# A change to a kernel

A Trainium2 kernel in raw Bass. Each change is traced through the code before it is run; then its result is given, and at the end why.

## The inputs

From the reference program:

~~~python
D_MODEL = 1024
BATCH = 1
SEQ = 256
DEPTH = 2
HEAD_DIM = 64
RET_HEADS = (3 * D_MODEL // 8) // HEAD_DIM
MOBA_HEADS = (3 * D_MODEL // 8) // HEAD_DIM
CONV_GROUPS = (D_MODEL // 4) // HEAD_DIM
RET_WIDTH = RET_HEADS * HEAD_DIM
MOBA_WIDTH = MOBA_HEADS * HEAD_DIM
CONV_WIDTH = CONV_GROUPS * HEAD_DIM
MIX_WIDTH = RET_WIDTH + MOBA_WIDTH + CONV_WIDTH
IN_WIDTH = 4 * RET_WIDTH + 3 * MOBA_WIDTH + 2 * CONV_WIDTH
D_FF = ((8 * D_MODEL // 3 + 255) // 256) * 256
RET_CHUNK = 256
RET_ROT_BASE = 10000.0
MOBA_BLOCK = 256
MOBA_TOPK = 3
MOBA_QBLOCK = 128
ROPE_THETA = 500000.0
ROPE_DIMS = HEAD_DIM // 4
CONV_KERNEL = 31
FFN_RES_WEIGHT = 0.5
EPS = 1e-6
PAD_MULT = 256
ROPE_DIM = HEAD_DIM // 4
Q_BLOCK = 128
NEG_INF = -1e30
RMS_EPS = 1e-6
NSA_HEADS = 4
NSA_CMP_LEN = 32
NSA_CMP_STRIDE = 16
NSA_CMP_HIDDEN = 128
NSA_SEL_LEN = 64
NSA_SEL_TOPK = 16
NSA_WINDOW = 512
NSA_FORCE_SCORE = 1e4
DIL_PATTERNS = ((128, 1), (512, 4), (2048, 16))
DIL_HEADS_PER_GROUP = 2
def setup_inputs(seed=0):
    out = dict(first_inputs(seed))
    for name, value in second_inputs(seed + 1).items():
        if name != "x":
            out[name + "_2"] = value
    return out
def setup_inputs(seed=0):
    import zlib
    import numpy as np
    out = dict(_drawn_inputs(seed))
    spreads = {}
    factors = {'ffn1_norm': 3.795,
     'conv_b': 2.842,
     'conv_ln_g': 5.642,
     'conv_ln_b': 6.081,
     'ffn2_norm': 5.314,
     'final_norm': 2.775,
     'norm_g_2': 3.057,
     'nsa_cmp_pe_2': 7.726}
    for name, (base, spread) in spreads.items():
        noise = np.random.default_rng([zlib.crc32(name.encode()), seed]).standard_normal(out[name].shape)
        drawn = base * np.exp(spread * noise) if base else spread * noise
        out[name] = jnp.asarray(drawn.astype(out[name].dtype))
    for name, factor in factors.items():
        out[name] = (out[name] * factor).astype(out[name].dtype)
    return out
~~~

## The kernel

This version passes the check below. Parts that the changes do not touch are left out, as marked.

~~~python
import concourse.bass as bass
from concourse import mybir
import numpy as np
from contextlib import ExitStack
F32 = mybir.dt.float32
F32R = mybir.dt.float32r
I32 = mybir.dt.int32
ALU = mybir.AluOpType
ACT = mybir.ActivationFunctionType
AX = mybir.AxisListType
P = 128
D = 1024
FF = 2816
S = 256
NEG = -1e30
EPS = 1e-6
# ... lines 17 to 19 left out
    at, out = 0, {}
# ... lines 21 to 24 left out
def constants():
# ... lines 26 to 72 left out
    c[:, cols["phalf"][0]] = -0.5
    c[:, cols["phalf"][0] + 1] = np.pi / 2
    return c
NR = 4
NH = 6
FFN_DEPTH, MIX_DEPTH = (3, 0), (4, 1)
TAIL = 3
# ... lines 80 to 85 stand in the diff
           for i in (range(4, 6) if gate else range(4))]
SUBS = ["f1", "m", "f2"] * 2 + ["F1", "M", "F2"] * 2
WO_TILES = ((3, 4), (5, 0), (6, 7), (1, 2))
WO_SEQ = ((0, 1), (0, 0), (1, 0), (1, 1), (2, 0), (3, 0), (2, 1), (3, 1))
# ... lines 90 to 96 left out
class Weights:
    def __init__(self, A):
        self.A, self.units, self.ada_at = A, [], 0
        ada = [0] * 3 + ADA_BY
        for si, kind in enumerate(SUBS):
# ... lines 102 to 107 left out
            elif kind in ("F1", "F2"):
                b = int(kind[1]) - 1
                W = A["ffn_w_in_2"][l, b]
# ... lines 111 to 124 left out
        self.landed, sums = [], [0] * NR
# ... lines 126 to 128 left out
    def gemm(self, label, W, K, *cols):
        w = sum(n for _, n in cols)
        for k0 in range(0, K, 4):
            n, at, src = min(4, K - k0), 0, []
# ... lines 133 to 136 left out
    def ada(self, upto, a, b):
        n = upto - self.ada_at
        for m in range(n):
            q, half = divmod(self.ada_at, 2)
            s, i = ADA_SEQ[q]
            l, j = divmod(s, 3)
            W = self.A["ada_w_2"][l]
            self.units.insert(a + (b - a) * (2 * m + 1) // (2 * n) + m, dict(
                kind="a", label=None, nk=4, w=512, q=q, half=half,
                src=[(wview(W, 4 * half, 4, (6 * j + i) * 512, 512), 0, 512)]))
# ... lines 147 to 158 left out
    def mix1(self, l):
        A = self.A
        for n in ORDER1:
            self.gemm(n, A["w_in"][l], 8, L1CH[n])
        W = A["w_out"][l]
# ... lines 164 to 167 left out
    def mix2(self, l, ada):
        A = self.A
        W = A["mix_w_in_2"][l]
# ... lines 171 to 178 left out
        W = A["mix_w_out_2"][l]
        for two in (((0, 0, 4),), ((1, 0, 2), (0, 4, 2)), ((0, 6, 2), (1, 2, 2)), ((1, 4, 4),)):
# ... lines 181 to 186 left out
class Memory:
    def __init__(self, nc, ctx):
        self.nc, self.top, self.end = nc, (nc.sbuf_base + 63) // 64 * 64, 0
# ... lines 190 to 194 left out
        self.ident, self.ones, self.tri, self.phalf = C("ident"), C("ones"), C("tri"), C("phalf")
# ... lines 196 to 203 left out
        sb, at = self.sb, self.at
# ... lines 205 to 208 left out
        self.raw = [sb(f"raw{i}", [P, 2048]) for i in range(NR)]
        self.wh = [sb(f"wh{i}", [P, 1024], F32R) for i in range(NH)]
        self.wl = [sb(f"wl{i}", [P, 1024], F32R) for i in range(NH)]
# ... lines 212 to 219 left out
        self.gaB = [sb(f"gaB{i}", [P, D]) for i in range(2)]
# ... lines 221 to 224 left out
        self.ssq = sb("ssq", [P, 8])
        self.ms = sb("ms", [P, 8])
        self.rr = sb("rr", [P, 4])
# ... lines 228 to 233 left out
        self.xg = at("xg", [P, 2, D], F32, self.top)
# ... lines 235 to 237 left out
        self.junk = sb("junk", [P, 512])
# ... lines 239 to 282 left out
        self.rows1 = at("rows1", [P, 128], F32, rows)
# ... lines 284 to 291 left out
        self.two = [ctx.enter_context(nc.psum_tensor(n, [P, 1024], F32)) for n in ("ps01", "ps23", "s45", "ps67")]
        self.s45 = self.two[2]
        self.ps = [self.two[b // 2][:, 512 * (b % 2):512 * (b % 2) + 512] for b in range(8)]
# ... lines 295 to 302 left out
        self.end = max(self.end, self.top)
        return t
class Sem:
    def __init__(self, handle, engine):
        self.handle, self.engine, self.n, self.at = handle, engine, 0, {}
class Landed:
    def __init__(self, handle):
        self.handle, self.engine, self.n = handle, None, 0
class Signals:
    def __init__(self, sem):
        self.sub, self.turned, self.prod = (Sem(sem(n), "PE") for n in ("s_sub", "s_turned", "s_prod"))
        self.hi, self.act = (Sem(sem(n), "ACT") for n in ("s_hi", "s_act"))
# ... lines 315 to 320 stand in the diff
            Landed(sem(n)) for n in ("s_cst0", "s_cst", "s_rows1", "s_rows2", "s_misc", "s_foxb", "s_gain", "s_out"))
        self.w1 = [Landed(sem(f"s_w1{i}")) for i in range(2)]
class Quiet:
# ... lines 324 to 331 left out
class Order:
    engine = None
    def __init__(self, k, e, count):
# ... lines 335 to 337 left out
        self.sub_of, self.lo_at, self.later = {}, {}, []
        self.free = [None] * 8
        self.tbank, self.ring4 = 6, 0
        self.reduces, self.reduced, self.ada, self.to_split = [], -1, {}, []
        self.xr = {(t, h): (self.s.x[t], 16) for t in range(2) for h in range(2)}
        self.sq, self.junk, self.rr_at = {}, None, None
        self.x_hi, self.x_lo, self.v_at = {}, {}, {}
# ... lines 345 to 347 left out
        self.rt_free, self.gab_free, self.col_free = None, [None, None], [None, None, None]
        self.jobs, self.posts = [], []
        self.foxb_free, self.x_sum = None, None
# ... lines 351 to 356 stand in the diff
        return sem, (name, self.ids[name])
    def wait_ge(self, *events):
        for ev in events:
            if ev is None or self.count:
                continue
            sem, key = ev
            if sem.engine is None:
                value, at, who = key, key, sem
            else:
                (value, at), who = sem.at[key], sem.engine
            if self.seen.get(who, 0) < at:
                self.e.wait_ge(sem.handle, value)
                self.seen[who] = at
    def then_inc(self, ins, event):
        sem, key = event
        ins.then_inc(sem.handle, 1)
        self.place += 1
        if self.count:
            assert key not in sem.at, key
            sem.n += 1
            sem.at[key] = (sem.n, self.place)
    def take(self, label, lowered=True):
# ... lines 379 to 384 left out
        hs, nk, un = self.sub_of[j]
        assert un["label"] == label, (un["label"], label)
        return j, hs, nk, un["w"]
    def ahead(self, n=None, behind=None):
        n = self.depth[0] if n is None else n
        behind = self.depth[1] if behind is None else behind
        while self.wsub < self.taken + n and self.made < len(self.k.w.subs):
            w = self.wsub
            self.make()
            if len(self.later) > behind:
                self.lower()
            if self.wsub > w:
                self.split_sums()
        while len(self.later) > behind:
            self.lower()
    def make(self):
        subs = self.k.w.subs
        u, k0, nk = subs[self.made]
        un = self.k.w.units[u]
        self.made += 1
        last = k0 + nk == un["nk"]
# ... lines 406 to 415 left out
        for k in range(k0, k0 + nk):
            kk = 4 * un["half"] + k
# ... lines 418 to 434 left out
        j, u, k0, nk, w, last = self.later.pop(0)
# ... lines 436 to 475 left out
        self.free[b] = (self.s.vec, ("modsum", q)) if i in (2, 3) else done
# ... lines 477 to 491 left out
    def gemm_sub(self, label, banks, X, kpos, K, ready):
        j, hs, nk, w = self.take(label)
# ... lines 494 to 496 left out
    def sub(self, j, hs, nk, w, banks, X, kpos, K, ready):
# ... lines 498 to 505 left out
        self.free[b] = (self.s.vec, ("cols2", "cols3", "posf")[i])
# ... lines 507 to 516 left out
    def square(self, t, h):
        done = self.new(self.s.act, "sq")
        self.square_part(t, h, done)
        self.sq[t, h] = self.junk = done
# ... lines 521 to 525 left out
        self.rr_at = done
# ... lines 527 to 534 left out
    def prep_turn(self, h, bb):
        p = self.prep_new(h, bb)
        self.turn_x(h, p, range(2))
        return p
    def turn_x(self, h, p, rows):
        pass
    def prep_hi(self, p, nx):
        for k, b, tk in p:
            done = self.new(self.s.act, "xh")
            self.x_hi_plain(k, b, tk, nx, done)
            self.x_hi[k] = self.x_hi[k + 1] = done
    def x_hi_plain(self, k, b, tk, nx, done):
        pass
    def prep_lo(self, p, nx):
        for k, b, tk in p:
            done = self.new(self.s.vec, "xl")
            self.x_lo_plain(k, b, nx, self.x_hi[k], done)
            self.free[b] = self.x_lo[k] = self.x_lo[k + 1] = done
# ... lines 553 to 566 stand in the diff
        self.turn_x(0, p0, range(2))
        self.turn_x(1, p1, (1,))
        self.prep_hi(p0 + p1, nx)
        self.prep_lo(p0 + p1, nx)
        self.square(1, 1)
        self.row_scale()
    def normed(self, t, nx):
        if nx[0] == "mod":
            self.row_scale(t, 1)
# ... lines 576 to 582 stand in the diff
            summed, self.rr_at = self.new(self.s.vec, "ms"), self.new(self.s.pow, "rr")
            self.scale_two(t, summed, self.rr_at)
    def gain_x(self, n, t, h):
        self.xg_at[t, h] = self.new(self.s.vec, "xg")
        self.gain_x_part(n, t, h, self.xg_at[t, h])
        if t and h:
            self.gab_free[1 - n] = self.xg_at[t, h]
# ... lines 590 to 599 left out
    def last_norm(self, t):
        pass
# ... lines 602 to 609 left out
    def turn_scaled(self, s, t, at, two=False):
# ... lines 611 to 624 left out
        self.free[b] = (self.s.act if p < 2 else self.s.vec, ("v", s, t, p))
# ... lines 626 to 645 left out
    def skewed(self, label, banks):
        nx, add_1, late = self.half
# ... lines 648 to 650 left out
        b0, b1 = self.next_t(), self.next_t()
        two = nx[0] == "final"
# ... lines 653 to 710 left out
    def add_x(self, t, h, b, tok, ga, between=lambda: None):
        done = self.new(self.s.vec, "x")
        if isinstance(ga, tuple):
            gained = self.new(self.s.vec, "gained")
            self.gain_part(t, h, b, tok, ga[0], gained)
            tok = gained
            self.gab_free[ga[0] % 2] = gained
        between()
        self.add_part(t, h, b, tok, ga, done)
        self.free[b] = self.xr[t, h] = done
    def gain_part(self, t, h, b, tok, s, done):
        pass
    def add_part(self, t, h, b, tok, ga, done):
        pass
    def into_x(self, label, banks2, X, K, ready, ga, nx, hook, start=None, td=None):
        plain, turned, p = nx[0] == "plain", False, None
# ... lines 727 to 732 stand in the diff
                hook(h, k)
                if h == 1 and k == 4 and plain:
                    self.prep(0, nx)
                    turned = True
            if h == 0:
                b0 = b
                if isinstance(ga, tuple):
                    self.need_ada(ga[0], 6)
# ... lines 741 to 755 left out
        two = [self.take(label) for _ in range((K - k) // 2)]
        self.ahead(NH - TAIL if not plain else 3, 0)
        first, last = (self.s.prod, ("tail", two[0][0])), (self.s.sub, two[-1][0])
        self.x_sum = last
        self.tail(0, two, b[0], X, k, K, ready)
        if plain and not turned:
            p = self.prep_turn(0, {0: self.next_t()})
        self.add_x(0, 1, b[0], first, ga)
        if p:
            self.prep_hi(p, nx)
        if nx[0] == "final":
            self.gain_x(nx[1], 0, 1)
        self.square(0, 1)
        if nx[0] == "final" and nx[2] is not None:
# ... lines 770 to 776 stand in the diff
                self.prep_lo(p, nx)
            self.leave(nx, b0)
            return
        self.normed(0, nx)
        def add_1(between=lambda: None):
            self.add_x(1, 1, b[1], last, ga, between)
# ... lines 783 to 793 stand in the diff
        self.depth = FFN_DEPTH
        def banks():
            b = (ring[0] % 6, (ring[0] + 1) % 6)
            ring[0] += 2
            return b
        def whole(label, b):
            k = 0
            while k < 8:
                n, td = self.gemm_sub(label, b, self.k.X, k, 8, self.XW)
# ... lines 803 to 854 left out
    def gate(self, t, b, w, tg, rs, done):
# ... lines 856 to 867 left out
    def attention(self, groups, fill, last, short=False):
# ... lines 869 to 956 left out
        self.free[7] = group.done = tl
# ... lines 958 to 967 left out
        st.need, st.rdy, st.gate, st.vw = (), None, None, list(vw)
# ... lines 969 to 971 left out
    def post(self, f, lag=LAG):
        self.posts.append((self.taken + lag, f))
# ... lines 974 to 992 left out
        self.free[b] = tl
# ... lines 994 to 996 left out
    def turn_heads(self, z, nb, dst, after, scale=1.0):
        out = []
        for b0 in range(0, nb, 2):
# ... lines 1000 to 1025 left out
    def heads_out(self, dst, zi, after, scale=1.0):
# ... lines 1027 to 1058 left out
            def post():
                b = self.next_t()
                tk, tp = self.new(s.turned, "u"), self.new(s.act, "u")
                self.turn_u(b, u[1], tk, tp)
                self.zt_free[1] = tk
                self.free[b] = tp
                conv["tok"] = [tp, tp]
# ... lines 1066 to 1070 left out
                def post():
                    rdy[n] = self.heads_out(m.qk[n], zi, r)
# ... lines 1073 to 1127 left out
        normed = (s.act, ("normed", l))
# ... lines 1129 to 1144 left out
        last = [None]
# ... lines 1146 to 1222 left out
    def mix2(self, l, a, nx):
# ... lines 1224 to 1238 left out
        def n1_done(b, tk):
# ... lines 1240 to 1248 left out
            def post():
                rdy["qn"], tkq = self.turn_heads(lambda i, t: z[:, t, i * P:(i + 1) * P], 2, m.qn, [rdy["ro"]])
                self.zt_free[0] = tkq
                for j, b in enumerate((self.next_t(), 4, 5, self.next_t())):
                    tk, kdr[j] = self.new(s.turned, "kd"), self.new(s.act, "kd")
                    self.turn_kd(l, j, b, tk, kdr[j])
# ... lines 1255 to 1262 stand in the diff
                r = self.heads_in(b, tk, zi, rot, False)
                def post():
                    rdy[n] = self.heads_out(m.qk[n], zi, r)
                self.post(post)
# ... lines 1267 to 1274 left out
        def fv_done(b, tk):
# ... lines 1276 to 1282 left out
            def post():
                self.fox_sums(l, 6, self.zt_free[0])
                self.free[6] = (s.vec, ("fa", l, 2))
# ... lines 1286 to 1335 left out
        self.free[b] = (s.vec, ("vbd", l, 3))
# ... lines 1337 to 1346 left out
        self.free[6] = (s.act, ("cmppT", l))
# ... lines 1348 to 1408 left out
        banks = [(2 - last_b[0], 3 - last_b[0]), last_b, (4, 5)]
# ... lines 1410 to 1424 left out
        ready = lambda k: (yt[k // 2], None)
# ... lines 1426 to 1473 left out
        self.free[5], self.junk = (self.s.vec, "cols1"), (self.s.act, "tables")
# ... lines 1475 to 1489 left out
    def store(self, t):
        pass
    def stored(self):
        pass
class Tensor(Order):
    engine = "PE"
    def transpose(self, out, src):
# ... lines 1497 to 1504 stand in the diff
        self.wait_ge(self.free[b], (s.rows2, 112))
        if i == 0:
            self.then_inc(self.transpose(m.ps[b][:, 0:128], m.rows2[:, :]), (s.turned, "rows2"))
# ... lines 1508 to 1512 left out
    def sub(self, j, hs, nk, w, banks, X, kpos, K, ready):
        m, s, e = self.m, self.s, self.e
        for k in range(nk):
            kk = kpos + k
            hi, lo = m.wh[hs][:, k * w:(k + 1) * w], m.wl[hs][:, k * w:(k + 1) * w]
            x_hi, x_lo = ready(kk)
            for t in range(2):
                o = m.ps[banks[t]][:, 0:w]
                self.wait_ge(self.lo_at[j], x_hi, self.free[banks[t]] if kk == 0 else None)
# ... lines 1522 to 1528 stand in the diff
        o, kk = m.ps[b], k
        for j, hs, nk, w in two:
            for i in range(nk):
                hi, lo = m.wh[hs][:, i * w:(i + 1) * w], m.wl[hs][:, i * w:(i + 1) * w]
                x_hi, x_lo = ready(kk)
                self.wait_ge(self.lo_at[j], x_hi, x_lo, self.free[b] if kk == 0 else None)
                e.matmul(o, X[0](kk, t), hi, start=kk == 0, stop=False)
                e.matmul(o, X[0](kk, t), lo, start=False, stop=False)
                ins = e.matmul(o, X[1](kk, t), hi, start=False, stop=kk == K - 1)
                kk += 1
            if t:
# ... lines 1540 to 1545 stand in the diff
        e.matmul(m.ps[b], m.onesr[:, :], m.ach[:, :], start=True, stop=False)
        self.then_inc(e.matmul(m.ps[b], m.onesr[:, :], m.acl[:, :], start=False, stop=True), (s.prod, ("red", q)))
    def turn_mod(self, q, b):
        m, s = self.m, self.s
# ... lines 1550 to 1552 left out
        self.then_inc(ins, (s.prod, ("red", q)))
    def turn_x(self, h, p, rows):
        m = self.m
        for t in rows:
            for k, b, tk in p:
                self.wait_ge(self.xr[t, h], self.free[b])
# ... lines 1559 to 1573 left out
        m, e, X = self.m, self.e, self.k.X
        o = m.ps[b]
        self.wait_ge(self.free[b])
        for i, (j, hs, nk, w) in enumerate(js):
# ... lines 1578 to 1584 left out
    def first_wl(self, js, b, x, i):
        m, e, X = self.m, self.e, self.k.X
        j, hs, nk, w = js[i]
# ... lines 1588 to 1591 left out
    def first_lo(self, js, b, s, which, end):
        m, e, X = self.m, self.e, self.k.X
        for i in which:
            j, hs, nk, w = js[i]
# ... lines 1596 to 1600 left out
        m, s, e, X = self.m, self.s, self.e, self.k.X
        o = m.ps[b]
        self.wait_ge(self.free[b])
        for i, (j, hs, nk, w) in enumerate(js):
# ... lines 1605 to 1723 left out
        ins = e.matmul(m.ps[b][0:76, 128:256], m.lf12[:, 1, :], m.tri[:, 0:P], start=False, stop=True)
# ... lines 1725 to 1749 left out
        ins = e.matmul(m.ps[b][:, 64:128], m.ptT[0][:, 256:384], m.w2d[:, l, 2, :], start=True, stop=True)
        self.then_inc(ins, (s.prod, ("kv", l)))
    def cmp_scores(self, l, qn):
        m = self.m
        for h in (0, 2, 1, 3):
            lo, b = 64 * (h % 2), 4 + h % 2
# ... lines 1756 to 1760 left out
        self.then_inc(ins, (self.s.prod, ("cmps", l)))
    def cmp_turn_p(self, l):
# ... lines 1763 to 1765 left out
        self.then_inc(self.transpose(m.ps[6][:, P:S], m.pt[0][:, P:S]), (self.s.turned, ("cmpp", l)))
    def branch(self, j, hs, nk, kpos, banks, yb):
        m, s, e, X = self.m, self.s, self.e, self.k.branches
        for k in range(nk):
            kk = kpos + k
            bi, ki = BR[kk]
            kn = (2, 1, 3)[bi]
            hi, lo = m.wh[hs][:, k * 512:(k + 1) * 512], m.wl[hs][:, k * 512:(k + 1) * 512]
            for t in range(2):
                b, c = banks[bi][t], slice(t * P, (t + 1) * P)
                self.wait_ge(self.lo_at[j], yb[kk], self.free[b] if ki == 0 else None)
                e.matmul(m.ps[b], X[0][kk][:, c], hi, start=ki == 0, stop=False)
                e.matmul(m.ps[b], X[0][kk][:, c], lo, start=False, stop=False)
                ins = e.matmul(m.ps[b], X[1][kk][:, c], hi, start=False, stop=ki == kn - 1)
        self.then_inc(ins, (s.sub, j))
class Scalar(Order):
    engine = "ACT"
    def begin(self):
        k, m, s, e = self.k, self.m, self.s, self.e
# ... lines 1785 to 1790 stand in the diff
        m, s, e = self.m, self.s, self.e
        self.wait_ge((s.vec, "cols1"))
        self.then_inc(e.activation(m.condT[:, :], m.cols1[:, 96:104], ACT.Silu), (s.act, "condT"))
        self.wait_ge((s.vec, "angle"))
        e.activation(m.sin1[:, :, :], m.an[0][:, :, :], ACT.Sin)
        self.wait_ge((s.vec, "angabs"), (s.cst, 16))
        self.then_inc(e.activation(m.cos1[:, :, :], m.an[2][:, :, :], ACT.Sin, scale=-1.0, bias=m.phalf[:, 1:2]),
                      (s.act, "cos1"))
# ... lines 1799 to 1805 stand in the diff
        m, s = self.m, self.s
        self.wait_ge((s.vec, ("mac", q, 7)), (s.prod, ("red", q - 1)) if q else None)
        self.then_inc(self.e.activation(m.ach[:, :], m.acc[q % 2][:, :], ACT.Copy), (s.act, ("ach", q)))
    def keep_mod(self, q, s, i, b, done):
# ... lines 1810 to 1813 left out
        self.wait_ge((self.s.prod, ("red", q)), self.gab_free[s % 2])
        self.then_inc(self.e.activation(m.gaB[s % 2][:, o:o + 512], m.ps[b], ACT.Copy,
                                        scale=1.0 if s % 3 == 1 else 0.5), done)
    def square_part(self, t, h, done):
        m = self.m
        self.wait_ge(self.xr[t, h], self.junk)
        self.then_inc(self.e.activation(m.junk[:, :], m.x[:, t, h * 512:(h + 1) * 512], ACT.Square, scale=1.0 / 32,
                                        accum_out=m.ssq[:, 2 * h + t:2 * h + t + 1]), done)
    def square_g_part(self, t, h, done):
        m = self.m
        self.wait_ge(self.xg_at[t, h], self.junk)
        self.then_inc(self.e.activation(m.junk[:, :], m.xg[:, t, h * 512:(h + 1) * 512], ACT.Square, scale=1.0 / 32,
                                        accum_out=m.ssq[:, 4 + 2 * h + t:5 + 2 * h + t]), done)
# ... lines 1827 to 1837 stand in the diff
        for kk in range(2):
            ins = self.e.activation(m.xh[:, k + kk, :], m.ps[b][:, kk * 256:(kk + 1) * 256], ACT.Copy, scale=nx[1](k + kk))
        self.then_inc(ins, done)
    def shifted(self, out, s, k, ps):
        m = self.m
        return self.e.activation(out, ps, ACT.Identity, scale=m.Gc[s % 3][:, k:k + 1], bias=m.shc[s % 3][:, k:k + 1])
    def shifted_v_part(self, s, t, p, b, o, tk):
# ... lines 1845 to 1847 left out
        self.wait_ge(tk, self.ada[s][3])
# ... lines 1849 to 1851 left out
    def shifted_hi_part(self, s, t, p, b, o, tk):
        m, c = self.m, slice(t * P, (t + 1) * P)
        if p < 2:
            self.wait_ge(tk, self.ada[s][3])
# ... lines 1856 to 1862 left out
    def gate(self, t, b, w, tg, rs, done):
        m = self.m
        self.wait_ge(tg, self.sg_free[t], self.rr_at if rs else None)
# ... lines 1866 to 1875 left out
    def score_part(self, st):
        m = self.m
        for sgm in st.segs:
            t, d = sgm["t"], m.pt[st.i][:, sgm["o"]:sgm["o"] + sgm["w"]]
            self.wait_ge(sgm["least"])
            self.then_inc(self.e.activation(d, d, ACT.Exp, bias=st.sm[:, t:t + 1], scale=-1.0,
                                            accum_out=st.sm[:, 4 + t:5 + t]), sgm["exp"])
# ... lines 1883 to 1885 left out
        ins = self.e.activation(m.ptT[st.i][:, st.po + r0 * P:st.po + (r0 + n) * P], m.ps[b][:, 0:n * P], ACT.Copy)
# ... lines 1887 to 1899 left out
    def y_part(self, k, after, pos, dst, b, tk, th, tl):
        hi = self.k.halves[dst][0][:, pos:pos + len(k), :].rearrange("p k s -> p (k s)")
# ... lines 1902 to 1905 left out
        ins = self.e.activation(dst[:, b0:b0 + n, :].rearrange("p k s -> p (k s)"), self.m.ps[b][:, 0:n * 256], ACT.Copy,
                                scale=scale)
# ... lines 1908 to 1926 left out
        ins = self.e.activation(m.upad[:, :, 30:286], m.ps[b].rearrange("p (c s) -> p c s", c=2), ACT.Copy)
# ... lines 1928 to 1970 left out
        self.then_inc(e.activation(ab, ab, ACT.Exp, scale=-1.0), (s.act, ("fexp", l)))
# ... lines 1972 to 1988 left out
        self.then_inc(self.e.activation(p15, p15, ACT.Exp, scale=0.125), (self.s.act, ("cmpe", l)))
# ... lines 1990 to 1997 left out
class Vector(Order):
    engine = "DVE"
    def own(self, ins, name):
        ev = self.new(self.s.vec, "own " + name)
        self.then_inc(ins, ev)
        return ev
# ... lines 2004 to 2028 left out
        ins = e.tensor_scalar(a1, a0, float(np.float32(1 / (2 * np.pi))), magic, ALU.mult, ALU.add)
        self.wait_ge(self.own(ins, "turns"))
        ins = e.tensor_scalar(a1, a1, -magic, None, ALU.add)
# ... lines 2032 to 2046 left out
    def split_lo(self, j, u, k0, nk, w):
        m, s = self.m, self.s
        n = nk * w
        hi = m.wh[j % NH][:, 0:n].bitcast(F32)
        self.wait_ge((s.hi, j))
        ins = self.e.tensor_tensor(m.wl[j % NH][:, 0:n], m.raw[u % NR][:, k0 * w:k0 * w + n], hi, ALU.subtract)
# ... lines 2053 to 2058 left out
        ins = self.e.scalar_tensor_tensor(out=a, in0=m.raw[u % NR][:, k * 512:k * 512 + 512], scalar=m.condT[:, kk:kk + 1],
                                          in1=a if kk else m.bt[q % 2][:, :], op0=ALU.mult, op1=ALU.add)
# ... lines 2061 to 2066 left out
    def keep_mod(self, q, s, i, b, done):
# ... lines 2068 to 2073 left out
        if i < 2:
            self.wait_ge(self.col_free[s % 3])
            self.then_inc(e.tensor_reduce(m.shc[s % 3][:, o:o + 4], v, AX.X, ALU.add), done)
            return
        self.then_inc(e.tensor_reduce(m.ms[:, 4:8], v, AX.X, ALU.add), (self.s.vec, ("modsum", q)))
        self.wait_ge((self.s.vec, ("modsum", q)), self.col_free[s % 3])
        g = m.cols1[:, 48 + 8 * s + o:48 + 8 * s + o + 4]
        self.then_inc(e.scalar_tensor_tensor(out=m.Gc[s % 3][:, o:o + 4], in0=m.ms[:, 4:8], scalar=1.0, in1=g,
                                             op0=ALU.add, op1=ALU.mult), done)
    def scale_part(self, t, n, summed, done):
        m, e = self.m, self.e
        self.wait_ge(*[self.sq[i, h] for i in range(t, t + n) for h in range(2)])
        self.then_inc(e.scalar_tensor_tensor(out=m.ms[:, t:t + n], in0=m.ssq[:, t:t + n], scalar=EPS,
                                             in1=m.ssq[:, 2 + t:2 + t + n], op0=ALU.add, op1=ALU.add), summed)
    def x_lo_plain(self, k, b, nx, hi, done):
        m = self.m
        self.wait_ge(hi)
        for kk in range(2):
# ... lines 2092 to 2095 left out
    def gain_x_part(self, n, t, h, done):
        m, c = self.m, slice(512 * h, 512 * h + 512)
        self.wait_ge(self.xr[t, h], (self.s.gain, 16 * (n + 1)), self.hb_free.get(4), self.hb_free.get(5))
        self.then_inc(self.e.tensor_tensor(m.xg[:, t, c], m.x[:, t, c], m.gaB[1 - n][:, c], ALU.mult), done)
    def scale_two(self, t, summed, done):
        m, e = self.m, self.e
        a, b, q = m.ms[:, t:t + 1], m.ms[:, 2 + t:3 + t], m.ssq
        self.wait_ge(*[self.sq[t, h] for h in range(2)])
        ins = e.scalar_tensor_tensor(out=a, in0=q[:, t:t + 1], scalar=EPS, in1=q[:, 2 + t:3 + t], op0=ALU.add, op1=ALU.add)
        self.wait_ge(self.own(ins, "ms"), self.sqg[t, 0])
# ... lines 2106 to 2117 stand in the diff
        self.then_inc(self.e.tensor_scalar(m.x[:, t, :], m.xg[:, t, :], m.rr[:, t:t + 1], None, ALU.mult), done)
    def scale_rows(self, s, t, h, two):
        m, c = self.m, slice(512 * h, 512 * h + 512)
        x, there = (m.xg, self.xg_at) if two else (m.x, self.xr)
        r = m.rr[:, 2 + t:3 + t] if two else m.rr[:, t:t + 1]
        self.wait_ge(self.rr_at, there[t, h])
        ins = self.e.tensor_scalar(self.scaled_to(two)[:, t, c], x[:, t, c], r, None, ALU.mult)
        self.then_inc(ins, (self.s.vec, ("xs", s, t, h)))
    def shifted_v_part(self, s, t, p, b, o, tk):
# ... lines 2127 to 2129 left out
        self.wait_ge(tk, self.ada[s][3])
# ... lines 2131 to 2135 left out
    def shifted_lo_part(self, s, t, p):
        m, e, c = self.m, self.e, slice(t * P, (t + 1) * P)
        self.wait_ge((self.s.act if p < 2 else self.s.vec, ("v", s, t, p)), self.shh(s, t, 2 * p + 1))
        v, hi, lo = (a[:, 2 * p:2 * p + 2, c] for a in (m.vT, m.xh, m.xl))
        self.then_inc(e.tensor_tensor(lo, v, hi.bitcast(F32), ALU.subtract), (self.s.vec, ("shl", s, t, p)))
    def gain_part(self, t, h, b, tok, s, done):
        m = self.m
        self.wait_ge(tok, self.ada[s][4 + h])
        self.then_inc(self.e.tensor_tensor(m.ps[b], m.ps[b], m.gaB[s % 2][:, h * 512:(h + 1) * 512], ALU.mult), done)
# ... lines 2145 to 2164 left out
    def h_part(self, c, i, b, tk, th, tl):
        m = self.m
        k = 4 * c + i
        hi, lo = (a[:, k:k + 2, :].rearrange("p k s -> p (k s)") for a in (m.hTh, m.hTl))
# ... lines 2169 to 2199 left out
        hi, lo = group.out
# ... lines 2201 to 2203 left out
        hi, lo = (a[:, pos:pos + len(k), :].rearrange("p k s -> p (k s)") for a in self.k.halves[dst])
# ... lines 2205 to 2231 left out
        a, src = m.cacc[:, c, :], m.upad[:, c, k:k + 256]
# ... lines 2233 to 2282 left out
        ins = e.tensor_reduce(sm0.rearrange("p (t h) -> p t h", t=2), q.rearrange("p t (h e) -> p t h e", e=64), AX.X, ALU.add)
# ... lines 2284 to 2291 left out
        ins = e.tensor_tensor(g, g, y, ALU.mult)
        self.wait_ge(self.own(ins, "gated"), (s.pow, ("retrr", l, j)))
        ins = e.tensor_tensor(q.rearrange("p t (h e) -> p t h e", e=64), g.rearrange("p t (h e) -> p t h e", e=64),
                              sm2.rearrange("p (t h) -> p t h", t=2).unsqueeze(3).broadcast_to([P, 2, 2, 64]), ALU.mult)
# ... lines 2296 to 2300 left out
        for j, src in enumerate((z[:, :, 256:320], z[:, :, 320:384], z[:, :, 384:448], z1[:, :, 0:64])):
# ... lines 2302 to 2314 left out
        ins = e.tensor_scalar(lf, lf, 0.0, None, ALU.min)
        both = [a.unsqueeze(2).broadcast_to([P, 2, 2, 6]) for a in (lf, ab)]
# ... lines 2317 to 2370 left out
    def cmp_softmax(self, l, gates):
# ... lines 2372 to 2379 left out
        self.wait_ge(self.own(e.tensor_scalar(dn, dn, 1e-30, None, ALU.max), "cmp"))
        self.wait_ge(self.own(e.reciprocal(dn, dn), "cmp"), gates)
        gv = m.ng[:, :, :].rearrange("p t (h c) -> p t h c", c=3)[:, :, :, 0]
        self.wait_ge(self.own(e.tensor_tensor(db, db, gv, ALU.mult), "cmp"))
# ... lines 2384 to 2386 left out
    def merge(self, l, hf, bi, b, tk, gate):
# ... lines 2388 to 2391 left out
        self.wait_ge(tk, *gate)
        self.then_inc(e.tensor_tensor(g[bi], m.two[b // 2][:, :].rearrange("p (t c) -> p t c", t=2), g[bi], ALU.mult), done)
# ... lines 2394 to 2396 left out
        elif bi == 2:
            self.wait_ge(done)
            self.then_inc(e.tensor_tensor(g[0], g[0], g[2], ALU.add), (s.vec, ("merged", l, hf)))
class Pool(Order):
    engine = "POOL"
    def split_lo_pool(self, j, u, k0, nk, w):
        m, s = self.m, self.s
        n = nk * w
        hi = m.wh[j % NH][:, 0:n].bitcast(F32)
        self.wait_ge((s.hi, j), self.rows_scaled)
        ins = self.e.tensor_tensor(m.wl[j % NH][:, 0:n], m.raw[u % NR][:, k0 * w:k0 * w + n], hi, ALU.subtract)
        self.then_inc(ins, (s.plo, j))
    def scale_part(self, t, n, summed, done):
        m = self.m
# ... lines 2411 to 2416 stand in the diff
        rr, ms = (a[:, 0:4].rearrange("p (n t) -> p t n", t=2)[:, t, :] for a in (m.rr, m.ms))
        self.then_inc(self.e.tensor_tensor(rr, ms, m.phalf[:, 0:1].broadcast_to([P, 2]), ALU.pow), done)
    def conv_norm(self, l, i):
        m, s = self.m, self.s
        if i == 3:
            self.wait_ge((s.vec, ("cn", l, 3)))
            ins = self.e.tensor_tensor(m.small[:, 120:128], m.small[:, 112:120], m.phalf[:, 0:1].broadcast_to([P, 8]), ALU.pow)
            self.then_inc(ins, (s.pow, ("convrr", l)))
    def ret_sum(self, l, j):
# ... lines 2426 to 2428 left out
        ins = self.e.tensor_tensor(sm2, sm1, m.phalf[:, 0:1].broadcast_to([P, 4]), ALU.pow)
        self.then_inc(ins, (s.pow, ("retrr", l, j)))
class Sync(Order):
    engine = "SP"
# ... lines 2433 to 2443 stand in the diff
        if i < 4:
            l, c = divmod(i, 2)
            e.dma_start(m.rows2[31 * i:31 * i + 31, :], A["conv_w"][l, :, c * P:(c + 1) * P]).then_inc(s.rows2.handle, 16)
        elif i == 4:
            e.dma_start(m.rows2[124:128, :], A["conv_b"].rearrange("l (c p) -> (l c) p", p=P)).then_inc(s.rows2.handle, 16)
        elif i == 5:
            src = A["nsa_cmp_pe_2"].rearrange("l v (j b) d -> (l v j) (b d)", b=2)
            e.dma_start(m.rows3[0:64, :], src).then_inc(s.rows2.handle, 16)
        elif i == 6:
            e.dma_start(m.posi[0:2, :], A["positions"].rearrange("a (t p) -> (a t) p", p=P)).then_inc(s.rows2.handle, 16)
        elif i == 7:
            e.dma_start(m.cst[:, 258:], A["cst"][:, 258:]).then_inc(s.cst.handle, 16)
        else:
            l, n = divmod(i - 8, 5)
            if n < 3:
                dst, src = m.w2d[:, l, n, :], A["nsa_cmp_w2_2"][l, n // 2]
            else:
                dst, src = m.lngb[:, l, n - 3, :], A[("conv_ln_g", "conv_ln_b")[n - 3]][l].partition_broadcast(P)
            e.dma_start(dst, src).then_inc(s.misc.handle, 16)
# ... lines 2463 to 2465 left out
    def load(self, u, *after):
        units = self.k.w.units
# ... lines 2468 to 2470 left out
        view = self.m.raw[u % NR][:, 0:un["nk"] * un["w"]].rearrange("p (k n) -> p k n", n=un["w"])
        self.wait_ge(*after)
        for piece in un["src"]:
            src, c0, w = piece[:3]
            k0, k1 = piece[3:] if len(piece) > 3 else (0, un["nk"])
            self.e.dma_start(view[:, k0:k1, c0:c0 + w], src).then_inc(self.s.raw[u % NR].handle, 16)
    def bias_row(self, q, after):
# ... lines 2478 to 2483 left out
        src = self.k.A["ada_b_2"][l:l + 1, o:o + 512]
        self.e.dma_start(self.m.bt[q % 2][0:1, :], src).then_inc(self.s.bias[q % 2].handle, 16)
    def fox_forget(self, l, after):
        self.wait_ge(self.foxb_free)
        src = self.k.A["fox_f_bias_2"][l].partition_broadcast(P)
        self.e.dma_start(self.m.small[:, 208:214], src).then_inc(self.s.foxb.handle, 16)
    def load_w1(self, l, after):
        self.wait_ge(after)
        for kv in range(2):
            dst = self.m.w1b[kv][:, :].rearrange("p (j n) -> p j n", n=128)
            src = self.k.A["nsa_cmp_w1_2"][l, kv].rearrange("(j p) n -> p j n", p=P)
            self.e.dma_start(dst, src).then_inc(self.s.w1[kv].handle, 16)
    def load_gain(self, n):
        self.wait_ge(self.gab_free[0] if n else None)
# ... lines 2498 to 2503 stand in the diff
            self.e.dma_start(self.k.out[0, t * P:(t + 1) * P, c], self.m.x[:, t, c]).then_inc(self.s.out.handle, 16)
    def stored(self):
        self.wait_ge((self.s.out, 64), (self.s.misc, 160), (self.s.bias[0], 16 * 18), (self.s.bias[1], 16 * 18))
class Kernel:
    def __init__(self, nc, ctx, A, out):
        self.A, self.out = A, out
# ... lines 2510 to 2513 left out
        self.X, self.Y, self.Y1, self.H = (self.parts(*self.halves[n]) for n in ("x", "y", "y1", "h"))
# ... lines 2515 to 2522 left out
        for engine in (Tensor, Scalar, Vector, Pool, Sync):
# ... lines 2524 to 2545 left out
def kernel(**inputs):
# ... lines 2547 to 2549 left out
    arrays, A = {}, {}
    given = {n: np.ascontiguousarray(inputs[n]) for n in _INS}
    given["cst"] = constants()
    for name, a in given.items():
        arrays[f"in_{name}"] = a
        A[name] = nc.dram_tensor(f"in_{name}", a.shape, mybir.dt.from_np(a.dtype), kind="ExternalInput").ap()
# ... lines 2556 to 2559 left out
~~~

## The check

Each version is built for the chip and then run in the instruction-level simulator with its race detector on. The run must end, and the outputs must be finite and agree with the reference within bounds. A version can fail by a data race, a semaphore race, a deadlock, NaN or inf, wrong values, a read of memory that it has not written, or a refusal by the build. The simulator fills memory that was never written with NaN and refuses most reads of bytes that still belong to an earlier tile.

## Change 1, to the kernel above

~~~diff
--- before.py
+++ after.py
@@ -80,6 +80,7 @@
 AGE = 3
 FK = 4
 LAG = 3
+LAST = 640
 ORDER1 = ("c", "mq", "mk", "mv", "rq", "rk", "rv", "rg")
 ADA_BY = [14, 14, 27, 40, 40, 54, 68, 68, 72]
 ADA_SEQ = [(s, i) for s, gate in ((0, 0), (1, 0), (0, 1), (2, 0), (1, 1), (3, 0), (2, 1), (4, 0), (3, 1), (5, 0), (4, 1), (5, 1))
@@ -315,6 +316,7 @@
         self.lo, self.vec = (Sem(sem(n), "DVE") for n in ("s_lo", "s_vec"))
         self.pow, self.plo = (Sem(sem(n), "POOL") for n in ("s_pow", "s_plo"))
         self.raw = [Landed(sem(f"s_raw{i}")) for i in range(NR)]
+        self.first = Landed(sem("s_first"))
         self.bias = [Landed(sem(f"s_bias{i}")) for i in range(2)]
         self.x = [Landed(sem(f"s_x{i}")) for i in range(2)]
         self.cst0, self.cst, self.rows1, self.rows2, self.misc, self.foxb, self.gain, self.out = (
@@ -351,6 +353,7 @@
         self.set_up, self.transfers = False, 0
         self.half = None
         self.rows_scaled = None
+        self.closed = None
         self.depth = FFN_DEPTH
     def new(self, sem, name):
         self.ids[name] = self.ids.get(name, 0) + 1
@@ -553,14 +556,20 @@
     def x_lo_plain(self, k, b, nx, hi, done):
         pass
     def enter(self, nx):
-        for n, p in enumerate(self.prep_turn(0, {0: 6, 1: 7}) + self.prep_turn(1, {0: 2, 1: 3})):
+        first = self.prep_turn(0, {0: 6, 1: 7})
+        self.turn_cols()
+        for n, p in enumerate(first + self.prep_turn(1, {0: 2, 1: 3})):
+            self.ahead(n, 0)
+            if n == 0:
+                self.ahead(1, 0)
             self.prep_hi([p], nx)
             self.prep_lo([p], nx)
-            self.ahead(min(n + 1, 3), 0)
         for h in range(2):
             for t in range(2):
                 self.square(t, h)
         self.row_scale()
+    def turn_cols(self):
+        pass
     def leave(self, nx, bb):
         p0, p1 = self.prep_new(0, {1: self.next_t()}), self.prep_new(1, dict(enumerate(bb)))
         self.turn_x(1, p1, (0,))
@@ -576,7 +585,7 @@
         elif nx[2] is None:
             self.row_scale(t, 1)
             for h in range(2):
-                self.xr[t, h] = (self.s.vec if t and h == 0 else self.s.act, ("final", t, h))
+                self.xr[t, h] = (self.s.act, ("final", t, h))
             self.last_norm(t)
             self.store(t)
         else:
@@ -727,6 +736,8 @@
         for h in range(2):
             b, k = start[h] if start else (banks2(), 0)
             end = K if h == 0 else max(k, K - (4 if plain else 2 * TAIL))
+            if h and nx[-1] is None:
+                self.closed = (b[1], end - 1)
             while k < end:
                 n, td = self.gemm_sub(label, b, X, k, K, ready)
                 k += n
@@ -770,7 +781,11 @@
             self.square_g(0, 1)
         if late:
             self.add_x(1, 0, b0[1], td, ga)
-        self.tail(1, two, b[1], X, k, K, ready)
+        if nx[-1] is None:
+            self.add_x(1, 1, b[1], td, ga)
+            self.tail_halves(two, b0, X, k, K, ready)
+        else:
+            self.tail(1, two, b[1], X, k, K, ready)
         if plain:
             self.add_x(1, 1, b[1], last, ga)
             if p:
@@ -783,11 +798,21 @@
         if nx[-1] is not None:
             self.half = nx, add_1, late
             return
-        add_1()
-        self.gain_x(nx[1], 1, 1)
-        self.square(1, 1)
-        self.normed(1, nx)
+        for c in range(2):
+            self.last_quarter(c, b0[c], ga[0])
+        self.last_scale()
+        self.xr[1, 0], self.xr[1, 1] = (self.s.vec, "last 0"), (self.s.act, "last 1")
+        self.last_row()
+        self.store(1)
     def tail(self, t, two, b, X, k, K, ready):
+        pass
+    def tail_halves(self, two, b, X, k, K, ready):
+        pass
+    def last_quarter(self, c, b, s):
+        pass
+    def last_scale(self):
+        pass
+    def last_row(self):
         pass
     def ffn(self, label, s, nx):
         ring = [0]
@@ -1255,8 +1280,10 @@
                     self.free[b] = kdr[j]
                 self.pt_free = [tk, tk]
                 self.cmp_blocks(l, kdr)
+            self.post(post)
+            def post_dq():
                 rdy["dq"], self.zt_free[1] = self.turn_heads(lambda i, t: z1[:, t, (i + 1) * P:(i + 2) * P], 3, m.qk["dq"], [rq])
-            self.post(post)
+            self.post(post_dq, LAG + 1)
         rope2 = (m.cos2, m.sin2, 8, cst)
         def q_done(n, zi, rot):
             def done(b, tk):
@@ -1497,8 +1524,10 @@
         n = src.shape[0]
         return self.e.transpose(out, src, self.m.ident[0:n, 0:n])
     def begin(self):
+        self.wait_ge((self.s.cst0, 16))
+    def turn_cols(self):
         m, s = self.m, self.s
-        self.wait_ge((s.cst0, 16), (s.rows1, 80))
+        self.wait_ge((s.rows1, 80))
         self.then_inc(self.transpose(m.ps[5][:, 0:104], m.rows1[0:104, :]), (s.turned, "rows1"))
     def setup_part(self, i, b):
         m, s = self.m, self.s
@@ -1522,7 +1551,7 @@
                 e.matmul(o, X[0](kk, t), hi, start=kk == 0, stop=False)
                 e.matmul(o, X[0](kk, t), lo, start=False, stop=False)
                 self.wait_ge(x_lo)
-                ins = e.matmul(o, X[1](kk, t), hi, start=False, stop=kk == K - 1)
+                ins = e.matmul(o, X[1](kk, t), hi, start=False, stop=kk == K - 1 or (banks[t], kk) == self.closed)
         self.then_inc(ins, (s.sub, j))
     def tail(self, t, two, b, X, k, K, ready):
         m, s, e = self.m, self.s, self.e
@@ -1540,6 +1569,24 @@
                 self.then_inc(ins, (s.sub, j))
         if t == 0:
             self.then_inc(ins, (s.prod, ("tail", two[0][0])))
+    def tail_halves(self, two, b, X, k, K, ready):
+        m, s, e = self.m, self.s, self.e
+        for c in range(2):
+            o, kk = m.ps[b[c]][:, 0:256], k
+            for j, hs, nk, w in two:
+                for i in range(nk):
+                    at = i * w + 256 * c
+                    hi, lo = m.wh[hs][:, at:at + 256], m.wl[hs][:, at:at + 256]
+                    x_hi, x_lo = ready(kk)
+                    self.wait_ge(self.lo_at[j], x_hi, x_lo, self.free[b[c]] if kk == k else None)
+                    e.matmul(o, X[0](kk, 1), hi, start=kk == k, stop=False)
+                    e.matmul(o, X[0](kk, 1), lo, start=False, stop=False)
+                    ins = e.matmul(o, X[1](kk, 1), hi, start=False, stop=kk == K - 1)
+                    kk += 1
+                if c:
+                    self.then_inc(ins, (s.sub, j))
+            if c == 0:
+                self.then_inc(ins, (s.prod, "half"))
     def sum_mod(self, q, b):
         m, s, e = self.m, self.s, self.e
         self.wait_ge((s.vec, ("acl", q)), self.free[b])
@@ -1785,6 +1832,7 @@
         e.dma_start(m.cst[:, 0:258], k.A["cst"][:, 0:258]).then_inc(s.cst0.handle, 16)
         for i, n in enumerate(("ffn1_norm", "mix_norm", "ffn2_norm")):
             e.dma_start(m.rows1[16 * i:16 * i + 16, :], k.A[n].rearrange("l (k p) -> (l k) p", p=P)).then_inc(s.rows1.handle, 16)
+        e.dma_start(m.rows1[96:104, :], k.A["c_2"].rearrange("a (k p) -> (a k) p", p=P)).then_inc(s.rows1.handle, 16)
         self.wait_ge((s.vec, "blank"))
         self.then_inc(e.activation(m.junk[:, 1:2], m.junk[:, 0:1], ACT.Copy), (s.act, "tables"))
     def angles(self):
@@ -1799,7 +1847,8 @@
     def split_hi(self, j, u, k0, nk, w):
         m, s = self.m, self.s
         n = nk * w
-        self.wait_ge((s.raw[u % NR], self.k.w.landed[u]), (s.sub, j - NH) if j >= NH else None)
+        landed = (s.raw[u % NR], self.k.w.landed[u]) if j else (s.first, 16)
+        self.wait_ge(landed, (s.sub, j - NH) if j >= NH else None)
         ins = self.e.activation(m.wh[j % NH][:, 0:n], m.raw[u % NR][:, k0 * w:k0 * w + n], ACT.Copy)
         self.then_inc(ins, (s.hi, j))
     def split_acc(self, q):
@@ -1827,11 +1876,25 @@
     def last_norm(self, t):
         m = self.m
         self.wait_ge(self.rr_at)
-        for h in (1,) if t else (0, 1):
+        for h in range(2):
             c = slice(512 * h, 512 * h + 512)
             self.wait_ge(self.xg_at[t, h])
             self.then_inc(self.e.activation(m.x[:, t, c], m.xg[:, t, c], ACT.Copy, scale=m.rr[:, t:t + 1]),
                           (self.s.act, ("final", t, h)))
+    def last_quarter(self, c, b, s):
+        m = self.m
+        self.wait_ge((self.s.vec, ("last x", c)), self.junk)
+        self.junk = (self.s.act, ("last square", c))
+        self.then_inc(self.e.activation(m.junk[:, 0:256], m.x[:, 1, 512 + 256 * c:768 + 256 * c], ACT.Square, scale=1.0 / 32,
+                                        accum_out=m.ssq[:, 3 + c:4 + c]), self.junk)
+    def last_row(self):
+        m, s = self.m, self.s
+        self.wait_ge((s.pow, "last"), (s.vec, ("last gained", 1)))
+        self.then_inc(self.e.activation(m.x[:, 1, LAST:D], m.xg[:, 1, LAST:D], ACT.Copy, scale=m.rr[:, 1:2]), (s.act, "last 1"))
+    def store(self, t):
+        if t:
+            self.wait_ge(self.xr[1, 1])
+            self.e.dma_start(self.k.out[0, P:S, LAST:D], self.m.x[:, 1, LAST:D]).then_inc(self.s.out.handle, 16)
     def x_hi_plain(self, k, b, tk, nx, done):
         m = self.m
         self.wait_ge(tk, (self.s.vec, "cols1"))
@@ -2106,12 +2169,27 @@
         ins = e.scalar_tensor_tensor(out=b, in0=a, scalar=EPS, in1=q[:, 4 + t:5 + t], op0=ALU.mult, op1=ALU.add)
         self.wait_ge(self.own(ins, "ms"), self.sqg[t, 1])
         self.then_inc(e.tensor_tensor(b, b, q[:, 6 + t:7 + t], ALU.add), summed)
-    def last_norm(self, t):
-        m = self.m
-        if t:
-            self.wait_ge(self.rr_at)
-            self.then_inc(self.e.tensor_scalar(m.x[:, t, 0:512], m.xg[:, t, 0:512], m.rr[:, t:t + 1], None, ALU.mult),
-                          (self.s.vec, ("final", t, 0)))
+    def last_quarter(self, c, b, s):
+        m, e = self.m, self.e
+        at = slice(512 + 256 * c, 768 + 256 * c)
+        ps, x = m.ps[b][:, 0:256], m.x[:, 1, at]
+        self.wait_ge(self.x_sum if c else (self.s.prod, "half"), self.ada[s][5])
+        ins = e.tensor_tensor(ps, ps, m.gaB[s % 2][:, at], ALU.mult)
+        self.wait_ge(self.own(ins, "last gate"), self.xr[1, 1])
+        self.then_inc(e.tensor_tensor(x, ps, x, ALU.add), (self.s.vec, ("last x", c)))
+        self.wait_ge((self.s.vec, ("last x", c)), (self.s.gain, 32))
+        self.then_inc(e.tensor_tensor(m.xg[:, 1, at], x, m.gaB[0][:, at], ALU.mult), (self.s.vec, ("last gained", c)))
+    def last_scale(self):
+        m, e, q = self.m, self.e, self.m.ssq
+        ms = m.ms[:, 1:2]
+        self.wait_ge(self.sq[1, 0], (self.s.act, ("last square", 0)))
+        ins = e.scalar_tensor_tensor(out=ms, in0=q[:, 1:2], scalar=EPS, in1=q[:, 3:4], op0=ALU.add, op1=ALU.add)
+        self.wait_ge(self.own(ins, "ms"), (self.s.act, ("last square", 1)))
+        self.then_inc(e.tensor_tensor(ms, ms, q[:, 4:5], ALU.add), (self.s.vec, "last ms"))
+    def last_row(self):
+        m, s = self.m, self.s
+        self.wait_ge((s.pow, "last"))
+        self.then_inc(self.e.tensor_scalar(m.x[:, 1, 0:LAST], m.xg[:, 1, 0:LAST], m.rr[:, 1:2], None, ALU.mult), (s.vec, "last 0"))
     def between_part(self, t, done):
         m = self.m
         self.wait_ge(self.rr_at)
@@ -2411,6 +2489,10 @@
         self.wait_ge(summed, (self.s.cst0, 16))
         ins = self.e.tensor_tensor(m.rr[:, t:t + n], m.ms[:, t:t + n], m.phalf[:, 0:1].broadcast_to([P, n]), ALU.pow)
         self.then_inc(ins, done)
+    def last_scale(self):
+        m, s = self.m, self.s
+        self.wait_ge((s.vec, "last ms"))
+        self.then_inc(self.e.tensor_tensor(m.rr[:, 1:2], m.ms[:, 1:2], m.phalf[:, 0:1], ALU.pow), (s.pow, "last"))
     def scale_two(self, t, summed, done):
         m = self.m
         self.wait_ge(summed, (self.s.cst0, 16))
@@ -2433,11 +2515,14 @@
     def begin(self):
         k, m, s, e = self.k, self.m, self.s, self.e
         A = k.A
+        e.dma_start(m.rows1[48:96, :], A["norm_g_2"].rearrange("l s (k p) -> (l s k) p", p=P)).then_inc(s.rows1.handle, 16)
         for t in range(2):
             e.dma_start(m.x[:, t, :], A["x"][0, t * P:(t + 1) * P, :]).then_inc(s.x[t].handle, 16)
-        e.dma_start(m.rows1[48:96, :], A["norm_g_2"].rearrange("l s (k p) -> (l s k) p", p=P)).then_inc(s.rows1.handle, 16)
-        e.dma_start(m.rows1[96:104, :], A["c_2"].rearrange("a (k p) -> (a k) p", p=P)).then_inc(s.rows1.handle, 16)
-        for u in range(NR):
+        src = k.w.units[0]["src"][0][0]
+        view = m.raw[0][:, :].rearrange("p (k n) -> p k n", n=512)
+        e.dma_start(view[:, 0:2, :], src[:, 0:2, :]).then_inc(s.first.handle, 16)
+        e.dma_start(view[:, 2:4, :], src[:, 2:4, :]).then_inc(s.raw[0].handle, 16)
+        for u in range(1, NR):
             self.load(u, None)
     def setup_load(self, i):
         m, s, e, A = self.m, self.s, self.e, self.k.A
@@ -2498,6 +2583,10 @@
         src = self.k.A["final_norm_g_2" if n else "final_norm"].partition_broadcast(P)
         self.e.dma_start(self.m.gaB[1 - n][:, :], src).then_inc(self.s.gain.handle, 16)
     def store(self, t):
+        if t:
+            self.wait_ge(self.xr[1, 0])
+            self.e.dma_start(self.k.out[0, P:S, 0:LAST], self.m.x[:, 1, 0:LAST]).then_inc(self.s.out.handle, 16)
+            return
         for h in range(2):
             c = slice(512 * h, 512 * h + 512)
             self.wait_ge(self.xr[t, h])
~~~

### Trace

1. Hunks in order.
- `LAST = 640` splits the columns of output rows 128..255.
- New semaphore `s.first`; new field `self.closed`.
- `enter`: the `rows1` transpose (bank 5) moves behind the first `prep_turn`; `ahead` moves before `prep_hi`.
- `normed`: both final halves come from ACT.
- `into_x`: `closed = (b[1], end - 1)`; for `nx[-1] is None`, an early `add_x(1, 1, b[1], td, ga)` and `tail_halves` into banks `b0`.
- End of `into_x`: `last_quarter`, `last_scale`, `last_row`, `store(1)`.
- `mix2`: the `dq` turn becomes its own post at `LAG + 1`.
- `Tensor.begin`/`turn_cols`; `stop` in `sub`; `Tensor.tail_halves` (`s.sub`, `s.prod "half"`).
- `Scalar.begin` loads `c_2`; `split_hi` waits on `s.first` for j = 0.
- Scalar and Vector `last_*`: `x`, `xg`, `junk`, `ssq[:, 3:5]`, `ms[:, 1:2]`; Pool writes `rr[:, 1:2]`.
- `Sync.begin`: unit 0 loads as two DMAs; `Sync.store(1)` covers columns 0:640.

2. Semaphore counts. `rows1`: three DMAs plus `c_2` from ACT, `norm_g_2` from SP, 5 × 16 = 80, equal to `(s.rows1, 80)`, the full count. `out`: two from `Sync.store(0)`, one from `Sync.store(1)`, one from `Scalar.store(1)`, 64, equal to `stored`. `raw[0]` gets 16 for unit 0; the constructor still computes `landed`, so unit 0 must have had one piece. `src[0][0]` with a 4 × 512 view fits one piece; `L1CH` and the first unit's construction are left out.

3. Does `s.first` cover what sub 0 reads? It covers `view[:, 0:2, :]`, elements 0:1024 of `raw[0]`. `wh` holds 1024 elements, so with w = 512 a sub has nk ≤ 2: j = 0 reads 0:1024 behind `(s.first, 16)`, j = 1 reads 1024:2048 behind `(s.raw[0], landed[0])`. `split_lo` waits `(s.hi, j)` and inherits that. The refill of `raw[0]` follows both subs' readers, so 16 cannot be met by a later DMA.

4. `enter` by hand: n = 0 runs `ahead(0, 0)`, which makes nothing when `wsub` and `taken` are 0, then `ahead(1, 0)`; n = 1 `ahead(1, 0)`, n = 2 `ahead(2, 0)`, n = 3 `ahead(3, 0)`. The final depth is 3 as before. A cycle? `x_hi_plain` waits `(s.vec, "cols1")`, which follows `(s.turned, "rows1")`. On PE, `turn_cols` waits only on a DMA count, and the transposes before it wait on `s.x` and `free[6]`, `free[7]`, initially None. `split_hi` waits on DMAs only. `cst0` is still awaited in `begin`, before any use of `ident`. Bank 5 is apart from 6, 7, 2, 3. The chain has no loop.

5. `closed`. With `TAIL = 3`, `end = K - 6`; bank `b[1]` gets `stop` at kk = K − 7. Can `nx[-1] is None` hold earlier? `normed` treats `nx[2] is None` as the storing norm; the tuples for "plain" are left out, but `nx[1]` is called as a function in `x_hi_plain`. `closed` is set after the h = 0 loop, and the banks differ from `b0`, so no earlier group stops early.

6. Early `add_x(1, 1, b[1], td, ga)`. `td` is the token of the last `gemm_sub` of h = 1; `gain_part` waits `tok` and `ada[s][5]`. PE is meanwhile writing `b[0]` (tail 0) and `b0`, other banks. The gate is linear: x + ga·(part one) + ga·(part two) equals the old sum.

7. `tail_halves`. c = 0 writes `ps[b0[0]][:, 0:256]` with weight columns 0:256 of each 512-wide k, c = 1 writes `ps[b0[1]]` with 256:512; both use `X(kk, 1)`. `start=kk == k` opens each group in its own bank. The first matmul waits `self.free[b[c]]`. Is `free[b0[1]]` current? The add of `b0[1]`, in the `h == 0` block or under `if late`, precedes the call in code, so `add_x` has set it. `(s.sub, j)` fires only at c = 1, the last reader of `wh`/`wl`; the Trainium skill, TensorE: Matmul & The Clock Gate, states that matmuls finish in program order, so it covers c = 0 too. `last = (s.sub, two[-1][0])` is still produced.

8. `Vector.last_quarter`. c = 0 waits `"half"`, c = 1 `x_sum`. Each instruction has one PSUM input with fp32 output. `at` = 512:768, 768:1024 matches the weight columns. The add waits `own("last gate")` and `xr[1, 1]`, the early add. `xg` waits `"last x"` and `(s.gain, 32)`; `gaB[0]` is `gaB[1 - n]` for n = 1. With the second block's slots ending at s = 5, the gate sits in `gaB[1]`, apart from `gaB[0]`. The dropped `hb_free` waits of `gain_x_part` were already met on DVE by `gain_x(nx[1], 0, 1)`.

9. `ssq` columns. ACT writes column 3 (c = 0) and 4 (c = 1), chained through `self.junk`. Column 4 is `square_g` for (0, 0), last used at the first "final" norm, long ordered by the DVE/ACT chain. `normed(0)` reads columns 0 and 2. `last_scale` sums columns 1, 3, 4 plus `EPS`, waiting `sq[1, 0]` and both squares: all 1024 columns at scale 1/32. `self.junk` is updated on Scalar only; no other engine's printed line uses it afterwards. `sq[1, 0]` and `xg[1, 0]` are made in left-out lines, as the old path also required.

10. `last_row` on DVE writes `x[:, 1, 0:640]`, reading `xg[:, 1, 0:640]`, waiting only `(s.pow, "last")`. That chains back: Pool waited `"last ms"`, DVE waited the squares, so ACT's reads of `x` are complete. Are DVE's own `xg` writes ordered? `xg[:, 1, 512:768]` is written at `"last gained", 0`, which also reads `x[:, 1, 512:768]`. DVE never waits on it directly. The Trainium skill, VectorE: DVE Perf Modes, warns that same-engine read-after-write needs a semaphore or an intervening instruction. DVE order: gate0, x0, gained0, gate1, x1, gained1, ms, ms. The wait `own("last gate")` for c = 1 is on the same counting semaphore `s.vec`; its value includes the increment of gained0, so reaching it means gained0 completed. Columns 512:640 are covered. ACT writes 640:1024 after `("last gained", 1)`, whose count covers gained0's read of 640:768 as well.

11. Pool `last_scale` writes `rr[:, 1:2]`; the cst0 wait was met by earlier `scale_part` calls. `normed(0)` writes column 0 only. SBUF operands only. Stores wait `"last 0"` and `"last 1"`; DRAM ranges 0:640 and 640:1024 are disjoint. `Scalar.store(0)` does nothing.

12. `post_dq`. `rdy["dq"]` and `zt_free[1]` are set one take later. Does a later writer of `z1` read `zt_free[1]` before the post runs? The call order of `heads_in` is left out. `pt_free` and `tk` do not depend on it.

13. Weighing. Every printed count agrees and every new read has a producer and a wait. The riskiest printed access is DVE's overwrite of `x[:, 1, 512:640]` and read of `xg` there, closed by `self.wait_ge(self.own(ins, "last gate"), self.xr[1, 1])` at c = 1. The delayed `zt_free[1]` remains possible as a race but nothing printed shows it. The forecast is a pass.

Verdict before the run: it passes the check (chance of passing: 70 in 100).

### Result

The version passed the check. It also gave the right result on a Trainium2 chip.

## Why change 1 passed

A near version failed with a data race:

~~~text
PsumBankConflict: PSUM bank conflict (core 0): DVE READ(ps01) and the earlier PE WRITE(ps01) both use PSUM bank 1, partitions 0-31, and nothing orders them: the earlier instruction is PE instruction #10314 and engine DVE is only synchronized with PE instructions through #10296.
Prior Instruction I-19958 :  PE Matmult out=[dt.float32@ps01_set+768:[[1024, 128], [1, 256]]] in=[dt.float32r@wh1_58_set+768:[[1024, 128], [1, 256]], dt.float32r@hTl_92_set+5504:[[5632, 128], [1, 128]]] start_tensor_calc=False stop_tensor_calc=True tile_size=(128, 128) tile_position=(0, 0)  update:S[s_sub]++1
[cut]
~~~

From that version to this one (the hunks that bear on the fault; 3 others are left out):

~~~diff
--- before.py
+++ after.py
@@ -780,5 +783,6 @@
             self.add_x(1, 0, b0[1], td, ga)
         if nx[-1] is None:
-            self.tail_halves(two, b[1], X, k, K, ready)
+            self.add_x(1, 1, b[1], td, ga)
+            self.tail_halves(two, b0, X, k, K, ready)
         else:
             self.tail(1, two, b[1], X, k, K, ready)
@@ -796,5 +800,5 @@
             return
         for c in range(2):
-            self.last_quarter(c, b[1], ga[0])
+            self.last_quarter(c, b0[c], ga[0])
         self.last_scale()
         self.xr[1, 0], self.xr[1, 1] = (self.s.vec, "last 0"), (self.s.act, "last 1")
@@ -1569,5 +1573,5 @@
         m, s, e = self.m, self.s, self.e
         for c in range(2):
-            o, kk = m.ps[b][:, 256 * c:256 * c + 256], k
+            o, kk = m.ps[b[c]][:, 0:256], k
             for j, hs, nk, w in two:
                 for i in range(nk):
@@ -1575,8 +1579,8 @@
                     hi, lo = m.wh[hs][:, at:at + 256], m.wl[hs][:, at:at + 256]
                     x_hi, x_lo = ready(kk)
-                    self.wait_ge(self.lo_at[j], x_hi, x_lo)
-                    e.matmul(o, X[0](kk, 1), hi, start=False, stop=False, skip_group_check=c == 1)
-                    e.matmul(o, X[0](kk, 1), lo, start=False, stop=False, skip_group_check=c == 1)
-                    ins = e.matmul(o, X[1](kk, 1), hi, start=False, stop=kk == K - 1, skip_group_check=c == 1)
+                    self.wait_ge(self.lo_at[j], x_hi, x_lo, self.free[b[c]] if kk == k else None)
+                    e.matmul(o, X[0](kk, 1), hi, start=kk == k, stop=False)
+                    e.matmul(o, X[0](kk, 1), lo, start=False, stop=False)
+                    ins = e.matmul(o, X[1](kk, 1), hi, start=False, stop=kk == K - 1)
                     kk += 1
                 if c:
@@ -2169,8 +2173,8 @@
         m, e = self.m, self.e
         at = slice(512 + 256 * c, 768 + 256 * c)
-        ps, x = m.ps[b][:, 256 * c:256 * c + 256], m.x[:, 1, at]
+        ps, x = m.ps[b][:, 0:256], m.x[:, 1, at]
         self.wait_ge(self.x_sum if c else (self.s.prod, "half"), self.ada[s][5])
         ins = e.tensor_tensor(ps, ps, m.gaB[s % 2][:, at], ALU.mult)
-        self.wait_ge(self.own(ins, "last gate"))
+        self.wait_ge(self.own(ins, "last gate"), self.xr[1, 1])
         self.then_inc(e.tensor_tensor(x, ps, x, ALU.add), (self.s.vec, ("last x", c)))
         self.wait_ge((self.s.vec, ("last x", c)), (self.s.gain, 32))
~~~

The end of `into_x` was the easiest place to break. DVE starts `last_quarter` for c = 0 on `(self.s.prod, "half")`, while PE is still running the c = 1 matmuls. This is safe because `tail_halves` writes `m.ps[b[c]][:, 0:256]`, one bank of `b0` per half, and `last_quarter(c, b0[c], ga[0])` reads each bank after its own token. `self.free[b[c]] if kk == k` guards the reuse of both banks.

The near version kept both halves in `b[1]`, as `m.ps[b][:, 256 * c:256 * c + 256]`. The message's write, `ps01_set+768`, 256 wide, updating `s_sub`, is bank 1, columns 256:512: the c = 1 half. The DVE read is one of the two c = 0 reads of columns 0:256, the gate multiply or the add, since c = 1 waits `self.x_sum`, which this very matmul raises; `"half"` would be PE #10296, and 6 k × 3 = 18 matmuls reach #10314.

The rule comes from the message and from the Trainium skill, PSUM — Partial Sum Buffer: two engines on one bank × quadrant collide even on disjoint columns, so the unordered pair can collide on a chip.

Because DVE reads `b[1]` early, `self.closed` ends that group, the halves open with `start=kk == k`, and the add waits `self.xr[1, 1]`; dropping any one alone is not run.

The trace in hindsight. The forecast was right. Steps 7 and 8 decided it: "opens each group in its own bank", with `"half"` and `x_sum` as tokens. Step 13 ranked the DVE access to columns 512:640 riskiest; the near run shows the overlap of c = 0's read with c = 1's matmuls was the sharper edge, and step 8 never tested it. At least two clauses are false, neither bearing on the verdict. Step 6 has PE still writing `b[0]` during the early add, but DVE has already waited on `first`, the end of tail 0, in `add_x(0, 1, b[0], first, ga)`. Step 8 gives each instruction one PSUM input, but the `xg` multiply has none.

Steps 2 (one piece for unit 0), 5 (the `nx` tuples), 7 (`late`), 8 (s = 5), 9 (`sq[1, 0]`) and 12 (`zt_free[1]`) rested on left-out lines. The pass of the whole check settles them in the simulator; the chip run shows a right result, not the absence of a race.

To carry over. When a matmul output is split into column halves so that DVE can start on the first half early, check that each half has its own PSUM bank and that the first matmul into each waits for that bank's last reader; disjoint columns of one bank still collide.
